# A change to a kernel

A Trainium2 kernel in raw Bass. Each change is traced through the code before it is run; then its result is given, and at the end why.

## The inputs

From the reference program:

~~~python
D_MODEL = 1024
BATCH = 1
SEQ = 512
DEPTH = 1
N_META = 16
D_MIX = D_MODEL
D_SC = D_MIX // 2
D_CF = D_MIX - D_SC
N_GROUPS_SC = 8
N_GROUPS_CF = 8
SC_WIDTH = 3
CF_WIDTH = 31
D_IN = 3 * D_SC + 2 * D_CF
PEER_HEADS = 8
PEER_N_KEYS = 128
PEER_N_EXPERTS = PEER_N_KEYS * PEER_N_KEYS
PEER_D_KEY = 256
PEER_D_HALF = PEER_D_KEY // 2
PEER_TOPK = 16
PEER_CHUNK = 256
EPS = 1e-6
FFN_HIDDEN = 2816
FFN_RESIDUAL_WEIGHT = 0.5
MLA_HEADS = 8
MLA_NOPE_DIM = 64
MLA_ROPE_DIM = 32
MLA_V_DIM = 64
Q_LORA_RANK = 192
KV_LORA_RANK = 128
ROPE_THETA = 10000.0
MAX_POS_OFFSET = 1024
FOX_HEADS = 8
FOX_HEAD_DIM = 64
FOX_WIDTH = FOX_HEADS * FOX_HEAD_DIM
FOX_BF_MIN = 1.0
FOX_BF_MAX = 6.0
MLA_WIDTH = MLA_HEADS * MLA_V_DIM
Q_BLOCK = 128
RMS_EPS = 1e-6
IN_SPLIT_SIZES = (Q_LORA_RANK, KV_LORA_RANK, MLA_ROPE_DIM,
                  FOX_WIDTH, FOX_WIDTH, FOX_WIDTH, FOX_HEADS,
                  D_MODEL, D_MODEL)
IN_WIDTH = sum(IN_SPLIT_SIZES)
_drawn_inputs = setup_inputs
def setup_inputs(seed=0):
    out = dict(first_inputs(seed))
    for name, value in second_inputs(seed + 1).items():
        if name != "x":
            out[name + "_2"] = value
    return out
def setup_inputs(seed=0):
    import zlib
    import numpy as np
    out = dict(_drawn_inputs(seed))
    spreads = {}
    factors = {'cf_ln_b': 2.936,
     'out_norm_g_sc': 3.05,
     'out_norm_g_cf': 2.974,
     'norm_ffn_g': 2.762,
     'ffn1_norm_2': 6.613,
     'mix_norm_2': 8.0,
     'mla_q_lat_norm_2': 8.0,
     'mla_kv_lat_norm_2': 8.0,
     'mla_q_nope_gain_2': 8.0,
     'mla_q_rope_gain_2': 8.0,
     'mla_k_nope_gain_2': 8.0,
     'mla_k_rope_gain_2': 8.0,
     'fox_q_gain_2': 8.0,
     'fox_k_gain_2': 8.0,
     'b_gate_2': 38.303,
     'ffn2_norm_2': 19.834}
    for name, (base, spread) in spreads.items():
        noise = np.random.default_rng([zlib.crc32(name.encode()), seed]).standard_normal(out[name].shape)
        drawn = base * np.exp(spread * noise) if base else spread * noise
        out[name] = __import__('jax').numpy.asarray(drawn.astype(out[name].dtype))
    for name, factor in factors.items():
        out[name] = (out[name] * factor).astype(out[name].dtype)
    return out
~~~

## The kernel

This version passes the check below. Parts that the changes do not touch are left out, as marked.

~~~python
from contextlib import ExitStack
import numpy as np
import concourse.bass as bass
from concourse import mybir
P = 128
F = mybir.dt.float32
U = mybir.dt.uint32
I32 = mybir.dt.int32
R = mybir.dt.float32r
BF = mybir.dt.bfloat16
ALU = mybir.AluOpType
ACT = mybir.ActivationFunctionType
X = mybir.AxisListType.X
EPS = 1e-6
D = 1024
NT = 4
NEG = -3.0e38
C0 = 0.7978845608028654
MAGIC = 12582912.0
TWO_PI = 6.283185307179586
C1 = 6.28125
C2 = float(np.float32(round((TWO_PI - C1) * 2 ** 22) / 2 ** 22))
C3 = float(np.float32(TWO_PI - C1 - C2))
ROWS = {}
COLS = {}
def lay(table, items):
    at = 0
    for name, n in items:
        table[name] = (at, n)
        at += n
    return at
NROW = lay(ROWS, [("g_ffn", 1024), ("g_fin", 1024), ("qr", 32), ("kr", 32), ("bf", 8), ("inv", 16), ("iota", 16)])
NCOL = lay(COLS, [("g_mix", 8), ("sc", 12), ("cf", 124), ("cf_b", 4), ("ln_g", 4), ("ln_b", 4), ("g_sc", 4),
                  ("g_cf", 4), ("g_f1", 8), ("g_m2", 8), ("g_ql", 2), ("g_kv", 1), ("bg", 16), ("g_f2", 8),
                  ("fq", 1), ("fk", 1), ("mq", 1), ("mk", 1), ("g_fc", 8)])
CHUNKS = {}
NCHUNK = lay(CHUNKS, [("cf", 4), ("sc", 4), ("bg", 2), ("wout", 4), ("wq", 8), ("keys", 1), ("f1", 22), ("d1", 12),
                      ("lat", 2), ("fqkv", 6), ("gate", 8), ("qb", 1), ("kvb", 1), ("br", 4), ("wo", 4),
                      ("f2", 22), ("d2", 12)])
CHUNKS["wr"] = (CHUNKS["wq"][0], 8)
def chain_order(p):
    def ffn(f, d):
        return [((f, i, p), 2048) for i in range(22)] + [((d, i, p), 1024 if i % 6 == 5 else 2048) for i in range(12)]
    return (ffn("f1", "d1") + [(("lat", i, p), 4 * 360) for i in range(2)]
            + [(("fqkv", i, p), 2048) for i in range(6)] + [(("gate", 0, p), 2048)]
# ... lines 46 to 51 stand in the diff
ORDER = ([(k, 2048) for k in [("wq", 2), ("sc", 0), ("sc", 1), ("sc", 2), ("wq", 3), ("sc", 3), ("bg", 0), ("wq", 4),
                              ("bg", 1), ("wq", 5), ("wout", 0), ("wout", 2), ("wq", 6), ("wq", 7), ("wout", 1), ("wout", 3)]]
         + [(("wr", i), 2048) for i in range(8)] + chain_order("A") + chain_order("B"))
SPLIT_LATE = ("f1", "d1", "lat", "fqkv", "gate", "br", "wo", "f2", "d2")
def is_split(key):
    return key[0] in SPLIT_LATE and key[2] == "B"
class Chunk:
    def __init__(self, i, key, n, s):
        self.i, self.key, self.n, self.s, self.slot = i, key, n, s, i % 3
        self.landed = 16 * (i // 3 + 2)
W = {}
SPLITS = []
for _i, (_key, _n) in enumerate(ORDER):
    W[_key] = Chunk(_i, _key, _n, len(SPLITS) if is_split(_key) else None)
    if is_split(_key):
        SPLITS.append(W[_key])
EARLY = 0
NPAIR = 7
PAIRS = 512
HALF = 256
START_ROW = 264
PACE = ((64, 3.95), (25, 3.4), (28, 2.1), (36, 3.05), (22, 2.8), (64, 3.95), (PAIRS, 2.6))
def clock(row):
    at, left = 0.0, row - START_ROW
    if left < 0:
        return 2.6 * left
    for n, us in PACE:
        if left <= n:
            break
        at, left = at + n * us, left - n
    return at + left * us
LAST_ON_PE = PAIRS - 7
ON_PE = [i < HALF + 8 or LAST_ON_PE <= i < PAIRS - 2 for i in range(PAIRS)]
SLOTS = 16
ROUTES = ([[n + 1] for n in range(9)] + [[10, 16], [11, 17], [12, 18], [13, 19], [14, 20], [15, 21], [22],
          [23, 24], [25, 26], [27], [28, 29], [30, 31]] + [[]] * 11)
ROUTE_AT = [0] * 32
# ... lines 89 to 97 left out
PIECES = [(name, c, j) for name, n in (("cf", 4), ("sc", 4), ("bg", 2)) for c in range(n) for j in range(2)]
# ... lines 99 to 103 left out
CALLS = [(0, 1, 2), (1, 1, NT), (2, 1, NT), (0, 2, NT)] + [(h, 1, NT) for h in range(3, 8)]
# ... lines 105 to 108 left out
        self.bank, self.before, self.nth, self.after, self.when = bank, before, nth, after, when
# ... lines 110 to 112 left out
    def add(self, stage, banks, us=0.0, told=True):
# ... lines 114 to 128 left out
def plan_banks():
    p = Plan()
    p.add("norm0", [0, 1] * 5)
    p.add("w0", [4, 5, 6, 7, 2, 3, 4, 5, 6, 7])
# ... lines 133 to 166 left out
    for x in "AB":
        p.at = 6
        def ffn(f):
# ... lines 170 to 173 left out
            else:
                for stage, n in (("up", 1), ("rate", 1), ("up", 21)):
# ... lines 176 to 234 left out
class Count:
    def __init__(self):
        self.n = 0
    def up(self):
        self.n += 1
        return 1
# ... lines 241 to 246 left out
def program(nc, x, meta, wts, uv, rows, cols, pos, ident, tri, mask, out):
    with ExitStack() as ctx:
        def sb(name, shape, dt=F):
            return ctx.enter_context(nc.sbuf_tensor(name, shape, dt))
        def sem(name):
            return ctx.enter_context(nc.semaphore(name))
        B = plan_banks().uses
        bank = [ctx.enter_context(nc.psum_tensor(f"bank{i}", [P, 512], F)) for i in range(8)]
        full = [sem(f"bank{i}_full") for i in range(8)]
        outs = [sem(f"bank{i}_out") for i in range(8)]
        resid = sb("resid", [P, NT, D])
        smalls = sb("smalls", [P, 1100])
        rowt = sb("rowt", [P, NROW])
        colt = sb("colt", [P, NCOL])
        idt = sb("idt", [P, P])
        trit = sb("trit", [P, P])
        onest = sb("onest", [P, P])
        ones1 = sb("ones1", [P, P])
        idb = sb("idb", [P, P], BF)
        maskb = sb("maskb", [P, P], BF)
        maskf = sb("maskf", [P, P])
        postt = sb("postt", [P, NT], I32)
        mh = sb("mh", [P, 8])
        base = -(-nc.sbuf_base // 64) * 64
        NA = (nc.sbuf_usable_end - base) // 4 // 16 * 16
        sb("arena", [P, (nc.sbuf_top - nc.sbuf_base) // 4 - 32])
        RAW = NA - 3 * 2048
        LOW = RAW - 2 * 4096
        def ar(name, off, n, dt=F):
            assert off + n <= NA
            return nc.alloc_sbuf_tensor_at(name, [P, n], dt, offset=base + 4 * off)[:]
        def row(name):
            a, n = ROWS[name]
            return rowt[:, a:a + n]
        def col(name, i, rows_=P):
            a, n = COLS[name]
            return colt[0:rows_, a + i:a + i + 1]
        at = [0]
        def small(n):
            at[0] += n
            assert at[0] <= 1100
            return smalls[:, at[0] - n:at[0]]
        w_in = [sem(f"weights_landed{i}") for i in range(3)]
        w_hi, w_lo, w_used = sem("weights_rounded"), sem("weights_split"), sem("weights_used")
        meta_in, const_in, late_in, keys_in = sem("meta_in"), sem("const_in"), sem("late_in"), sem("keys_in")
# ... lines 292 to 298 stand in the diff
        sq_wide, rt_wide, silu_cf = sem("wide_squared"), sem("wide_root"), sem("cf_silu")
        cen, nrm, y_rs = sem("cf_centred"), sem("y_scaled"), sem("y_rate")
        y_hi = sem("y_gained")
        sc_done = sem("sc_done")
        slots_in = [sem(f"first_landed{i}") for i in range(NPAIR)]
        masks = sem("masks_made")
        ft_hi, ft_lo, h_hi, h_lo = sem("rows_rounded"), sem("rows_split"), sem("hidden_rounded"), sem("hidden_split")
        yt_hi, mt_sum, mt_hi = sem("mixer_rounded"), sem("branches_added"), sem("branches_rounded")
        pairs_in = [sem(f"pair_landed{i}") for i in range(NPAIR)]
        dotted, diagd, v_used = sem("dotted"), sem("diag_made"), sem("v_used")
        routed, topped, expd = sem("routed"), sem("top_found"), sem("gates_exp")
        g_step = sem("gate_sum_inverted")
        gated, curved, weighed = sem("gates_ready"), sem("act_gelu"), sem("weighed")
        x2_done = sem("x2_done")
        fin_sq, fin_ms, fin_rs = sem("final_squared"), sem("final_mean"), sem("final_rate")
        added, silud = sem("row_added"), sem("hidden_silu")
        lf_a, lf_b, lf_c, c_made = sem("forget_sum"), sem("forget_abs"), sem("forget_log"), sem("forget_ready")
        angled, sined = sem("angle"), sem("sine")
        lat_sq, lat_ms, lat_rs, lat_scaled = sem("lat_squared"), sem("lat_mean"), sem("lat_rate"), sem("lat_scaled")
        hn_ms, hn_rs, kr_done = sem("head_mean"), sem("head_rate"), sem("key_rope_made")
        gains = sem("query_gains_scaled")
        ext_q, ext_k = sem("fq_extended"), sem("fk_extended")
        least, mixed = sem("row_least"), sem("mixed")
        qm_done = sem("mla_rows")
        m_add = sem("branch_sum")
        sig_done = sem("gates_sigmoid")
        rates_ok, rate_diag, h_scaled = sem("rates_ready"), sem("rate_diag"), sem("hidden_scaled")
        wbufs = [ar(f"raw{i}", RAW + 2048 * i, 2048) for i in range(3)]
        hbufs = [ar(f"half{i}", LOW + 4096 * i, 4096, R).rearrange("p (s n) -> p s n", s=2) for i in range(2)]
        nss, nqs, nrs = small(25), small(25), small(25)
        hrs = small(4)
        MISC, CHAIN, PAIR = 2048, 3584, RAW - 2048 * NPAIR
        S0, S1 = PAIR - 8192, PAIR - 6144
        pair = [ar(f"pair{i}", PAIR + 2048 * i, 2048) for i in range(NPAIR)]
        wq0, wq1 = ar("wq_first", CHAIN, 2048), ar("wq_second", 0, 2048)
        def by_tap(name, at_, n):
            return ar(name, at_, 4 * n).rearrange("p (c t) -> p c t", c=4)
        XT0 = ar("xt0", S0, 8 * TILE0_TOKENS).rearrange("p (k t) -> p k t", k=8)
        upad0, zpad0 = by_tap("upad0", S0 + 1152, 174), by_tap("zpad0", CHAIN + 10240, 146)
        YT0 = ar("yt0", CHAIN + 11264, 1024).rearrange("p (k t) -> p k t", k=8)
# ... lines 339 to 344 stand in the diff
        YTR = ar("yt_rest", S1, 8 * REST).rearrange("p (k t) -> p k t", k=8)
        upadr, zpadr = by_tap("upad_rest", S1 + 3072, 30 + REST), by_tap("zpad_rest", 0, 2 + REST)
        WIDE = S1 + 3072 + 4 * (30 + REST)
        tmpr = [ar(f"factor{i}", CHAIN + 8704 + REST * i, REST) for i in range(2)]
        wide_ms = [ar(f"wide_ms{i}", a, 512) for i, a in enumerate((WIDE, WIDE + 512, CHAIN + 9472))]
        wide_var = [ar(f"wide_var{i}", a, REST) for i, a in enumerate((WIDE, WIDE + REST, CHAIN + 9472, CHAIN + 9472 + REST))]
        rstdr = ar("rstd_rest", WIDE + 1024, REST)
        assert WIDE + 1024 + REST <= PAIR
        yms, yrs, warm = small(8), small(8), small(1)
        S = ar("scores", S0, 8192).rearrange("p (t g n) -> p t g n", t=4, g=16)
        HN = [ar(f"hn{t}", a, 1024) for t, a in enumerate((CHAIN + 10240, CHAIN + 10240, 0, 1024))]
        HD = [[ar(f"hd{t}{j}", a + 1024 * j, 1024) for j in range(2)] for t, a in enumerate((CHAIN, S0))]
        HT = ar("ht", CHAIN + 4096, 4096).rearrange("p (t k n) -> p t k n", t=4, k=8)
        QS = [ar(f"qs{i}", CHAIN + 8192 + 256 * i, 256) for i in range(2)]
        QT = [ar(f"qt{i}", CHAIN + 8192 + 1024 * i, 1024).rearrange("p (s t) -> p s t", s=2) for i in range(2)]
        kbuf = ar("keys", CHAIN + 2048, 2048)
        kv_ = kbuf.rearrange("p (g n) -> p g n", g=16)
        diag = [ar(f"diag{i}", CHAIN + 11264 + 128 * i, 128) for i in range(8)]
        assert CHAIN + 12288 + 288 <= S0
        misc = [MISC]
        def scratch(name, n, dt=F):
            misc[0] += n
            return ar(name, misc[0] - n, n, dt)
        cand, ohb = scratch("cand", 256), scratch("ohb", 512)
        vals = scratch("vals", 32).rearrange("p (s k) -> p s k", s=2)
        idu = scratch("idu", 32, U).rearrange("p (s k) -> p s k", s=2)
        pu = scratch("pu", 16, U)
        pu2 = scratch("pu2", 32, U).rearrange("p (s n) -> p s n", s=2)
        ef = scratch("ef", 32).rearrange("p (s n) -> p s n", s=2)
        gat = scratch("gat", 16 * SLOTS).rearrange("p (b n) -> p b n", b=SLOTS)
        idx = scratch("idx", 16 * SLOTS, U).rearrange("p (b n) -> p b n", b=SLOTS)
        sm = scratch("sm", 4 * SLOTS).rearrange("p (b n) -> p b n", b=SLOTS)
        assert misc[0] <= CHAIN
        actv, cact, sact, hgate = (small(8) for _ in range(4))
        tact, wgt, minus = small(8), small(8), small(1)
        LAYER = CHAIN + 6144
        assert LAYER + 12544 <= PAIR - 2048 + 2 * 256
        KFT = {x: ar(f"kft{x}", a, 2048).rearrange("p (h t) -> p h t", h=8) for x, a in zip("AB", (CHAIN, PAIR))}
        KMT = {x: ar(f"kmt{x}", a + 2048, 2048).rearrange("p (h t) -> p h t", h=8) for x, a in zip("AB", (CHAIN, PAIR))}
        VV = {x: ar(f"vv{x}", a + 4096, 1024).rearrange("p (t n) -> p t n", t=2) for x, a in zip("AB", (CHAIN, PAIR))}
        VM = {x: ar(f"vm{x}", a + 5120, 1024).rearrange("p (t n) -> p t n", t=2) for x, a in zip("AB", (CHAIN, PAIR))}
# ... lines 386 to 416 left out
        assert MISC + 512 + 1024 <= CHAIN and PAIR + 6144 <= LOW
        FTS = {"1": [FT2[0], ar("ft_early", LAYER + 10752, 8 * HALF, R).rearrange("p (k t) -> p k t", k=8)], "m": FT2, "2": parted("ft_late", CHAIN, CHAIN + 2048, 8)}
# ... lines 419 to 454 left out
        def taken(e, stage, n):
            b = B[stage, n]
            e.wait_ge(outs[b.bank], b.after)
# ... lines 458 to 475 left out
        def loads(e):
# ... lines 477 to 487 left out
            def first(n):
                (name, k), place, slot = FIRST_LOADS[n]
                if name == "wout":
                    filled(e, "w0", n - 6)
# ... lines 492 to 499 left out
            e.dma_start(colt[:], cols).then_inc(const_in, 16)
# ... lines 501 to 507 left out
            for dst, src in ((onest, ident[1]), (ones1, ident[2]), (trit, tri), (maskf, mask), (rowt, rows),
                             (postt, pos)):
                e.dma_start(dst[:], src).then_inc(late_in, 16)
# ... lines 511 to 530 left out
        def products(e):
# ... lines 532 to 561 left out
            def tile0_in(n):
                name = FIRST_LOADS[n][0][0]
                w = first_weights(n).rearrange("p (k n) -> p k n", k=8)
                a, b_ = (16, TILE0_TOKENS) if name == "bg" else (0, TILE0_TOKENS)
                o, done = fresh("w0", n)
                for j in range(2):
                    for kt in range(8):
                        ins = mm(o[:, j * (b_ - a):(j + 1) * (b_ - a)], w[:, kt, j * P:(j + 1) * P], XT0[:, kt, a:b_],
# ... lines 570 to 575 left out
            def rest_in(n, part):
                name, c, j = PIECES[n]
                if name == "cf":
# ... lines 579 to 654 left out
            e.wait_ge(taps_done, 4)
            colsum("mean", 0, [YT0[:, 4 + ct, :] for ct in range(4)], P)
# ... lines 657 to 660 left out
            y_out("ysc", 0, first_weights(10).rearrange("p (k n) -> p k n", k=4), lambda k: YT0[:, k, :], 0)
            e.wait_ge(sq_wide, 2)
            mean_squares("ms", 0, [wide0[1]])
            y_out("ysc", 1, first_weights(11).rearrange("p (k n) -> p k n", k=4), lambda k: YT0[:, k, :], 0)
# ... lines 665 to 667 left out
            y_out("ycf", 0, first_weights(12).rearrange("p (k n) -> p k n", k=4), lambda k: YT0[:, k, :], 4)
            y_out("ycf", 1, first_weights(13).rearrange("p (k n) -> p k n", k=4), lambda k: YT0[:, k, :], 4)
# ... lines 670 to 707 left out
            def later():
                yield MEAN
                e.wait_ge(taps_done, 8)
# ... lines 711 to 730 left out
            def call(c):
                h, a, b_ = CALLS[c]
                n = (b_ - a) * P
                yield CALL_ROW[c]
                for t in range(a, b_):
# ... lines 736 to 738 left out
                for s in range(2):
                    o, done = fresh("q3", 2 * c + s)
                    for kt in range(8):
                        if kt % 4 == 0:
                            yield CALL_ROW[c] + (4 * s + kt // 2 if n > P else 0)
                        ins = mm(o[:, 0:n].rearrange("p (t n) -> p t n", n=P), w[:, kt, s * P:(s + 1) * P], HT[:, a:b_, kt, :],
# ... lines 745 to 747 left out
                for s in range(2):
                    taken(e, "q3", 2 * c + s)
                    o, done = fresh("S3", 2 * c + s)
                    for t in range(b_ - a):
# ... lines 752 to 859 left out
            def rates_out(k):
                o, done = fresh("rate" + k + "B", 0)
# ... lines 862 to 1045 left out
        def vector(e):
            vs_ = Count()
            def mine():
                e.wait_ge(v_step, vs_.n)
            def tt(o, a, b, op):
                return e.tensor_tensor(o, a, b, op)
            def ts(o, a, s1, s2, op0, op1=None):
                return e.tensor_scalar(o, a, s1, None, op0) if op1 is None else e.tensor_scalar(o, a, s1, s2, op0, op1)
            def stt(o, a, s, b, op0, op1):
                return e.scalar_tensor_tensor(out=o, in0=a, scalar=s, in1=b, op0=op0, op1=op1)
            def mean_of(k, i, n=P):
                c = NORMS[k] + i
                e.wait_ge(n_sq, c + 1)
                ts(nqs[0:n, c:c + 1], nss[0:n, c:c + 1], 1.0 / D, EPS, ALU.mult, ALU.add).then_inc(n_ms, 1)
            def split(s, steps=(0, 1)):
                if s is not None:
                    c = SPLITS[s]
                    for m in steps:
                        cut = slice(m * c.n // 2, (m + 1) * c.n // 2)
                        e.wait_ge(w_hi, 2 * s + m + 1)
                        tt(half(s)[:, 1, cut], wbufs[c.slot][:, cut], half(s)[:, 0, cut].bitcast(F),
                           ALU.subtract).then_inc(w_lo, 1)
            def tile_in(i, n, off):
                ga = COLS["g_mix"][0]
                for q in range(2):
                    o, out_ = filled(e, "norm0", 2 * i + q)
                    pv = o[:].rearrange("p (j n) -> p j n", j=4)[:, :, 0:n]
                    gv = colt[:, ga + 4 * q:ga + 4 * q + 4].unsqueeze(2).to_broadcast([P, 4, n])
                    tt(XT0[:, 4 * q:4 * q + 4, off:off + n], pv, gv, ALU.mult).then_inc(out_, 1)
            def conv(dst, src, wname, k, ct, base_, n, nth, after_):
                w0, last = COLS[wname][0] + ct * k, 0
                for j in range(1, k):
                    if j == 1:
                        e.wait_ge(first_tap, nth)
                    else:
                        e.wait_ge(v_step, last)
                    ins = stt(dst, src[:, ct, base_ + j:base_ + j + n], colt[:, w0 + j:w0 + j + 1], dst, ALU.mult, ALU.add)
                    if j == k - 1:
                        ins.then_inc(after_, 1)
                    else:
# ... lines 1086 to 1091 stand in the diff
                return tt(dst, o[:, a:b_], tmp0[(nth - 1) % 2], ALU.mult).then_inc(out_, 1)
            e.memset(mh[:], -0.5).then_inc(padded, 1)
            e.memset(upad0[:, :, 0:30], 0.0).then_inc(padded, 1)
            e.memset(zpad0[:, :, 0:2], 0.0).then_inc(padded, 1)
            e.memset(minus, -1.0).then_inc(padded, 1)
            e.memset(warm, 1.0).then_inc(padded, 1)
            e.wait_ge(const_in, 32)
            tt(id2, idt[:, 0:64], idt[:, 64:128], ALU.add).then_inc(masks, 1)
            mean_of(0, 0, 16)
            mean_of(0, 1)
# ... lines 1102 to 1108 stand in the diff
                    for g in (a, b_):
                        if g is not None and n and next(taps0[g], 0) is None:
                            n -= 1
                    if n == before:
                        return
            factored("w0", 0, upad0[:, 0, 30:30 + T], 1, 0, T)
            weave(10, 0)
            factored("w0", 1, upad0[:, 1, 30:30 + T], 2, 0, T)
            weave(14, 0, 1)
            factored("w0", 2, upad0[:, 2, 30:30 + T], 3, 0, T)
            weave(16, 0, 1)
            factored("w0", 3, upad0[:, 3, 30:30 + T], 4, 0, T)
            weave(16, 1, 2)
            mean_of(0, 2)
            factored("w0", 4, zpad0[:, 0, 2:2 + T], 5, T, 2 * T)
            weave(8, 1, 2)
            mean_of(0, 3)
            weave(8, 1, 2)
            factored("w0", 5, zpad0[:, 1, 2:2 + T], 6, T, 2 * T)
            weave(8, 2, 3)
            mean_of(0, 4)
            taken(e, "w0", 3)
            e.tensor_copy(upadr[:, :, 0:30], upad0[:, :, 144:174]).then_inc(heads_kept, 1)
            weave(8, 2, 3)
            factored("w0", 6, zpad0[:, 2, 2:2 + T], 7, T, 2 * T)
            weave(16, 2, 3)
            factored("w0", 7, zpad0[:, 3, 2:2 + T], 8, T, 2 * T)
            weave(99, 2, 3)
            weave(99, 0, 1)
            taken(e, "w0", 7)
            e.tensor_copy(zkept, zpad0[:, :, 144:146]).then_inc(v_step, vs_.up())
            zkept_at = vs_.n
            convs = [conv(YT0[:, ct, :], zpad0, "sc", 3, ct, 16, P, 5 + ct, sc_done) for ct in range(4)]
            for _ in range(2):
                for g in convs:
                    next(g)
            def centred(i, dst, n):
                o, out_ = filled(e, "mean", i)
                tt(dst, dst, o[:, 0:n].unsqueeze(1).to_broadcast([P, 4, n]), ALU.subtract).then_inc(out_, 1)
            def gated_y(stage, n, cols_, dst, nth, inc=True):
                o, out_ = filled(e, stage, n)
                e.wait_ge(sc_done, nth)
                ins = tt(dst, dst, o[:, cols_], ALU.mult)
                if inc:
                    ins.then_inc(out_, 1)
            centred(0, YT0[:, 4:8, :], P)
            for ct in range(4):
                gated_y("w0", 8 + ct // 2, slice(ct % 2 * P, ct % 2 * P + P), YT0[:, ct, :], ct + 1, ct % 2)
            def y_mean(stage, n, a, b_):
                o, out_ = filled(e, stage, n)
                ts(yms[:, a:b_], o[:, 0:b_ - a], 1.0, EPS, ALU.mult, ALU.add).then_inc(out_, 1)
            def add_tile(stage, n, t, h, scale=None, after=None):
                o, out_ = filled(e, stage, n)
                r = resid[:, t, h * 512:(h + 1) * 512]
                if after is not None:
                    taken(e, stage, after)
                if scale is None:
                    tt(r, o[:], r, ALU.add).then_inc(out_, 1)
                else:
                    stt(r, o[:], scale, r, ALU.mult, ALU.add).then_inc(out_, 1)
            def variance(i, dst, n):
                o, out_ = filled(e, "var", i)
                ts(dst, o[:, 0:n], 1.0, EPS, ALU.mult, ALU.add).then_inc(out_, 1)
            def spread(i, dst, rate_, n):
                e.wait_ge(rt_wide, i + 1)
                e.reciprocal(rate_, rate_).then_inc(v_step, vs_.up())
                mine()
                tt(dst, dst, rate_.unsqueeze(1).to_broadcast([P, 4, n]), ALU.mult).then_inc(nrm, 1)
            taps = [conv(YTR[:, 4 + ct, :], upadr, "cf", 31, ct, 0, REST, 9 + ct, taps_done) for ct in range(4)]
# ... lines 1178 to 1192 left out
            spread(0, YT0[:, 4:8, :], rstd0, P)
# ... lines 1194 to 1202 left out
            def normed_in(k, gname):
                stage = "norm" + k if k[0] != "m" else "norm_" + k
                ga = COLS[gname][0]
# ... lines 1206 to 1208 left out
                for n in range(4):
# ... lines 1210 to 1212 left out
                    gv = colt[:, ga + 4 * q:ga + 4 * q + 4].unsqueeze(2).to_broadcast([P, 4, P])
                    tt(FT[:, 4 * q:4 * q + 4, i * P:(i + 1) * P], four(o[:]), gv, ALU.mult).then_inc(out_, 1)
            def turned_gained(k, i, gname, tmps, qs=(0, 1)):
                stage, ga = "norm" + k if k[0] != "m" else "norm_" + k, COLS[gname][0]
                for q in qs:
                    n = 2 * i + q
                    o, out_ = filled(e, stage, n)
                    gv = colt[:, ga + 4 * q:ga + 4 * q + 4].unsqueeze(2).to_broadcast([P, 4, P])
# ... lines 1221 to 1258 left out
            def second_ffn(f):
# ... lines 1260 to 1264 left out
                taken(e, f"rate{f}B", 0)
# ... lines 1266 to 1287 left out
            def turned_angle(shift):
                ts(KI, ANG, 1.0 / TWO_PI, shift, ALU.mult, ALU.add).then_inc(v_step, vs_.up())
                mine()
                ts(KI, KI, MAGIC, None, ALU.add).then_inc(v_step, vs_.up())
                mine()
                ts(KI, KI, MAGIC, None, ALU.subtract).then_inc(v_step, vs_.up())
                mine()
                stt(RR, KI, -C1, ANG, ALU.mult, ALU.add).then_inc(v_step, vs_.up())
                mine()
                stt(RR, KI, -C2, RR, ALU.mult, ALU.add).then_inc(v_step, vs_.up())
                mine()
                stt(RR, KI, -C3, RR, ALU.mult, ALU.add).then_inc(v_step, vs_.up())
                mine()
                if shift:
                    ts(RR, RR, TWO_PI / 4, None, ALU.add).then_inc(v_step, vs_.up())
                    mine()
                ts(RR, RR, 3.1415925, -3.1415925, ALU.min, ALU.max).then_inc(angled, 1)
            def positions(c):
                if c == 4:
                    e.tensor_copy(PF, postt[:]).then_inc(v_step, vs_.up())
                    mine()
                    tt(ANG, PF.unsqueeze(2).to_broadcast([P, 4, 16]), row("inv").unsqueeze(1).to_broadcast([P, 4, 16]),
                       ALU.mult).then_inc(v_step, vs_.up())
                    mine()
# ... lines 1312 to 1315 left out
                if c == 12:
                    e.wait_ge(sined, 2)
                    for dst, src, q in ((ANG, COS, 0), (SG1, SIN, 0), (RR, COS, 1), (KI, SIN, 1)):
                        g = row("qr")[:, 16 * q:16 * q + 16].unsqueeze(1).to_broadcast([P, 4, 16])
                        tt(dst, src, g, ALU.mult).then_inc(v_step, vs_.up())
# ... lines 1321 to 1325 left out
            def head_means(parts, tmp, src):
                tt(tmp, src, src, ALU.mult).then_inc(v_step, vs_.up())
                mine()
                for a, b_ in parts:
                    ss, _, _ = place(heads[0] + parts.index((a, b_)))
                    e.tensor_reduce(ss, tmp[:, :, a:b_], X, ALU.add).then_inc(v_step, vs_.up())
                mine()
                for a, b_ in parts:
                    ss, q, _ = place(heads[0])
                    heads[0] += 1
                    ts(q, ss, 1.0 / (b_ - a), EPS, ALU.mult, ALU.add).then_inc(hn_ms, 1)
            def head_scaled(dst, n):
# ... lines 1338 to 1340 left out
                return tt(dst, dst, r.unsqueeze(2).to_broadcast([P, 8, n]), ALU.mult)
# ... lines 1342 to 1346 left out
            def extend(which, p, signal):
                c, o, v_ = (64, 65, -1.0) if which == "fq" else (65, 64, 1.0)
                mine()
# ... lines 1350 to 1353 left out
            def rope(dst, src, k, tables, tmp):
                c1, s1, c2, s2 = (x.unsqueeze(1).to_broadcast([P, k, 16]) for x in tables)
                a, b_, c_, d_ = (tmp[:, i * k * 16:(i + 1) * k * 16].rearrange("p (h n) -> p h n", h=k)
                                 for i in range(4))
                x1, x2 = src[:, :, 0:16], src[:, :, 16:32]
                mine()
                tt(a, x1, c1, ALU.mult).then_inc(v_step, vs_.up())
                tt(b_, x2, s2, ALU.mult).then_inc(v_step, vs_.up())
                tt(c_, x2, c2, ALU.mult).then_inc(v_step, vs_.up())
                tt(d_, x1, s1, ALU.mult).then_inc(v_step, vs_.up())
                mine()
                tt(dst[:, :, 0:16], a, b_, ALU.subtract).then_inc(v_step, vs_.up())
                return tt(dst[:, :, 16:32], c_, d_, ALU.add)
            def prepared(p, n):
# ... lines 1368 to 1377 left out
                if n in (4 + later, 15 + later):
                    mine()
# ... lines 1380 to 1388 left out
            def gate_scaled(c):
# ... lines 1390 to 1392 left out
                for piece in SIGS["B"]:
                    n = piece.shape[1] // HALF
                    if 0 <= first - at < n:
                        dst = piece[:, (first - at) * HALF:(first - at + 2) * HALF]
                    at += n
                tt(dst.rearrange("p (j t) -> p j t", j=2), o[:].rearrange("p (j t) -> p j t", j=2),
                   RATE["m"].unsqueeze(1).to_broadcast([P, 2, HALF]), ALU.mult).then_inc(out_, 1)
            def attention(p):
                t0, nth = T0[p], NTH[p]
                for n in range(38):
# ... lines 1403 to 1429 left out
                    if 0 <= r < 32 and r % 8 == 7:
# ... lines 1431 to 1433 left out
                        mine()
# ... lines 1435 to 1440 left out
            def chain(p):
# ... lines 1442 to 1477 left out
                mine()
# ... lines 1479 to 1484 left out
                for i in range(2):
# ... lines 1486 to 1490 left out
                    stt(KR[:, t, :], LAT[:, i, 320:352], qr_[:, 8 + t:9 + t], row("kr"), ALU.mult,
# ... lines 1492 to 1564 left out
                if p == "A":
                    ga, gb = COLS["g_fc"][0], COLS["g_f1"][0]
                    tt(colt[:, ga:ga + 8], colt[:, ga:ga + 8], colt[:, gb:gb + 8], ALU.mult).then_inc(v_step, vs_.up())
# ... lines 1568 to 1570 left out
                    mine()
# ... lines 1572 to 1574 left out
            def scaled_row(c, t, dst, gname):
                return stt(dst, resid[:, t, :], nrs[:, c:c + 1], row(gname), ALU.mult, ALU.mult)
# ... lines 1577 to 1594 left out
            def rest():
# ... lines 1596 to 1598 left out
                for ct, due in enumerate((24, 32, 36, 42)):
# ... lines 1600 to 1602 left out
                    for _ in conv(YTR[:, ct, :], zpadr, "sc", 3, ct, 0, REST, 13 + ct, sc_done):
# ... lines 1604 to 1635 left out
            def top16(dst, di, src, after=None):
                e.max(dst[:, 0:8], src).then_inc(v_step, vs_.up())
                yield
                mine()
                e.max_index(di[:, 0:8], dst[:, 0:8], src).then_inc(v_step, vs_.up())
                yield
                mine()
                e.match_replace(src, dst[:, 0:8], src, NEG).then_inc(v_step, vs_.up())
                yield
                mine()
                e.max(dst[:, 8:16], src).then_inc(v_step, vs_.up())
                yield
                mine()
                ins = e.max_index(di[:, 8:16], dst[:, 8:16], src)
# ... lines 1650 to 1658 left out
            def route(n):
# ... lines 1660 to 1666 left out
                for s in range(2):
                    mine()
                    yield from top16(vals[:, s, :], idu[:, s, :], S[:, t_, 2 * h + s, :])
                mine()
# ... lines 1671 to 1673 left out
                mine()
# ... lines 1675 to 1682 left out
                mine()
# ... lines 1684 to 1687 left out
                mine()
                tt(oh, oh, idu.unsqueeze(2).to_broadcast([P, 2, 16, 16]), ALU.mult).then_inc(v_step, vs_.up())
                yield
                mine()
                e.tensor_reduce(ef, oh, X, ALU.add).then_inc(v_step, vs_.up())
                yield
                mine()
                if n < SLOTS:
                    if n >= 2:
                        taken(e, "perm", 2 * n - 4)
                    stt(ixf[n % 2], ef[:, 0, :], 128.0, ef[:, 1, :], ALU.mult, ALU.add).then_inc(routed, 1)
                else:
                    stt(idx[:, r, :], ef[:, 0, :], 128.0, ef[:, 1, :], ALU.mult, ALU.add).then_inc(routed, 1)
# ... lines 1701 to 1713 left out
            def add_row(i):
# ... lines 1715 to 1718 left out
                stt(r, pair[i % NPAIR][:, 1024:2048], wgt[:, i % 8:i % 8 + 1], r, ALU.mult, ALU.add).then_inc(added, 1)
# ... lines 1720 to 1790 left out
            mine()
# ... lines 1792 to 1794 left out
        def scalar(e):
            ss = Count()
# ... lines 1797 to 1831 left out
            def factor(n):
                o, _ = filled(e, "w0", n)
                if n >= 2:
                    taken(e, "w0", n - 2)
                a, f = (TILE0_TOKENS, ACT.Sigmoid) if n < 4 else (0, ACT.Copy)
                act(tmp0[n % 2], o[:, a:a + TILE0_TOKENS], f).then_inc(tmp_made, 1)
            def tap(dst, src, wname, k, ct, bias, base_, n):
                w0 = COLS[wname][0] + ct * k
                w, s = colt[:, w0:w0 + 1], src[:, ct, base_:base_ + n]
                if bias is None:
                    act(dst, s, ACT.Copy, scale=w).then_inc(first_tap, 1)
                else:
                    act(dst, s, ACT.Identity, scale=w, bias=bias).then_inc(first_tap, 1)
            def cf_tap(ct):
                taken(e, "w0", ct)
                tap(YT0[:, 4 + ct, :], upad0, "cf", 31, ct, col("cf_b", ct), 16, P)
            def sc_tap(ct):
                taken(e, "w0", 4 + ct)
                tap(YT0[:, ct, :], zpad0, "sc", 3, ct, None, 16, P)
# ... lines 1851 to 1869 left out
            act(warm, warm, ACT.Sqrt).then_inc(s_step, ss.up())
            def gained(dst, gname, ct):
                act(dst, dst, ACT.Copy, scale=col(gname, ct)).then_inc(y_hi, 1)
# ... lines 1873 to 1875 left out
            act(wide0[0].rearrange("p (c n) -> p c n", c=4), YT0[:, 4:8, :], ACT.Square).then_inc(sq_wide, 1)
            for n in (8, 9):
                taken(e, "w0", n)
            act(wide0[1].rearrange("p (c n) -> p c n", c=4), YT0[:, 0:4, :], ACT.Square).then_inc(sq_wide, 1)
            e.wait_ge(sq_wide, 2)
            for ct in range(4):
                gained(YT0[:, ct, :], "g_sc", ct)
            taken(e, "var", 0)
            act(rstd0, rstd0, ACT.Sqrt).then_inc(rt_wide, 1)
            e.wait_ge(s_step, ss.n)
            act(warm, warm, ACT.Silu).then_inc(s_step, ss.up())
            e.wait_ge(nrm, 1)
            for ct in range(4):
                act(YT0[:, 4 + ct, :], YT0[:, 4 + ct, :], ACT.Silu, scale=col("ln_g", ct), bias=col("ln_b", ct)).then_inc(silu_cf, 1)
            filled(e, "ms", 0)
            e.wait_ge(silu_cf, 4)
            act(wide0[1].rearrange("p (c n) -> p c n", c=4), YT0[:, 4:8, :], ACT.Square).then_inc(sq_wide, 1)
            e.wait_ge(sq_wide, 3)
            for ct in range(4):
                gained(YT0[:, 4 + ct, :], "g_cf", ct)
# ... lines 1896 to 1900 left out
            def rest_tap(ct):
                taken(e, "R", 2 * ct)
                e.wait_ge(heads_kept, 1)
                tap(YTR[:, 4 + ct, :], upadr, "cf", 31, ct, col("cf_b", ct), 0, REST)
# ... lines 1905 to 1937 left out
            def rates_in(k):
                o, out_ = filled(e, "rate" + k + "B", 0)
# ... lines 1940 to 1980 left out
            def heads_out(stage, n0, n, dst, i, gain):
                for q in range(2):
                    o, out_ = filled(e, stage, n0 + q)
                    act(dst[0:n, 4 * q:4 * q + 4, i * P:(i + 1) * P], o[0:n, :].rearrange("p (j t) -> p j t", j=4),
                        ACT.Copy, scale=col(gain, 0, n)).then_inc(out_, 1)
            def prepared(p, n):
# ... lines 1987 to 1993 left out
                if n in (4, 15):
                    i = n // 15
                    e.wait_ge(kr_done, 2 * (NTH[p] + 1))
                    for h in range(2):
# ... lines 1998 to 2000 left out
                        act(d[:, :, 64:96], KR2[:, T0[p] + i, :].unsqueeze(1).to_broadcast([P, 4, 32]),
                            ACT.Copy).then_inc(s_step, ss.up())
                        act(VM[p][:, i, h * 256:(h + 1) * 256].rearrange("p (h n) -> p h n", h=4), src[:, :, 64:128],
                            ACT.Copy).then_inc(s_step, ss.up())
# ... lines 2005 to 2009 left out
            def gate_in(p, c):
                o, out_ = filled(e, "gate" + p, c)
                act(SIG[p][2 * c], o[:, 0:HALF], ACT.Identity, bias=col("bg", 2 * c)).then_inc(s_step, ss.up())
                act(SIG[p][2 * c + 1], o[:, HALF:2 * HALF], ACT.Identity, bias=col("bg", 2 * c + 1)).then_inc(out_, 1)
            def second_sigmoids(a, b_):
                e.wait_ge(s_step, ss.n)
                for x in range(a, b_):
# ... lines 2017 to 2061 left out
            def chain(p):
# ... lines 2063 to 2095 left out
                def forgets():
# ... lines 2097 to 2099 left out
                    act(LB[:, two], LA[:, two], ACT.Exp, scale=-1.0).then_inc(s_step, ss.up())
                    e.wait_ge(s_step, ss.n)
# ... lines 2102 to 2104 left out
                for i in range(2):
# ... lines 2106 to 2109 left out
                    act(TMP[:, 0:192], LAT[:, i, 0:192], ACT.Square, accum_out=qs[:, t:t + 1]).then_inc(s_step, ss.up())
                    act(TMP[:, 192:320], LAT[:, i, 192:320], ACT.Square,
                        accum_out=qs[:, 4 + t:5 + t]).then_inc(s_step, ss.up())
# ... lines 2113 to 2136 left out
                for i in range(2):
# ... lines 2138 to 2140 left out
                    act(QLT[:, 0, sl], o[:, 0:P], ACT.Copy, scale=col("g_ql", 0)).then_inc(s_step, ss.up())
                    act(QLT[0:64, 1, sl], o[0:64, P:2 * P], ACT.Copy, scale=col("g_ql", 1, 64)).then_inc(s_step, ss.up())
# ... lines 2143 to 2147 left out
                e.wait_ge(s_step, ss.n)
# ... lines 2149 to 2202 left out
            def call(c):
                h, a, b_ = CALLS[c]
                n = (b_ - a) * P
# ... lines 2206 to 2209 left out
                for s in range(2):
                    yield CALL_ROW[c] + (9 + s if n > P else 3)
                    o, out_ = filled(e, "S3", 2 * c + s)
                    act(S[:, a:b_, 2 * h + s, :], o[:, 0:n].rearrange("p (t n) -> p t n", t=b_ - a), ACT.Copy).then_inc(out_, 1)
# ... lines 2214 to 2286 left out
            def gates(n):
                r = n % SLOTS
                e.wait_ge(topped, RANK[n] + 1)
                act(sm[:, r, 0:1], gat[:, r, 0:1], ACT.Copy, scale=-1.0).then_inc(s_step, ss.up())
                e.wait_ge(s_step, ss.n)
# ... lines 2292 to 2316 left out
            gates(0)
            first, strands = Paced(chain("A")), (Paced(heads()), Paced(rest()), Paced(calls()))
            for n in range(32):
                for k in range(16):
                    i, j = 16 * n + k, (16 * n + k) % 8
                    weigh(i)
                    if ON_PE[i]:
                        if i >= 8:
                            row_used(e, i - 8)
                        e.wait_ge(weighed, i + 1)
                        if i < HALF:
                            act(diag[j][:, 0:64], id2, ACT.Copy, scale=wgt[:, j:j + 1]).then_inc(diagd, 1)
                        else:
                            act((diag if i < LAST_ON_PE else late_diag)[j], idt[:], ACT.Copy, scale=wgt[:, j:j + 1]).then_inc(diagd, 1)
                    for r, row_ in TOP_ROW.items():
                        if row_ == i:
                            gates(r)
                    if k == (7 if n == 8 else 2) and n and n % 8 == 0:
                        final_row(n // 8 - 1)
                    for strand in strands:
                        strand.until(i)
                    first.until(clock(i))
                    if i == PAIRS - 3:
                        row_used(e, PAIRS - 5)
                        rounded(EARLY)
            first.until(1e9)
            final_row(NT - 1)
            turned_first("1B", 1, nearly)
            rounded(EARLY + 1)
            e.wait_ge(x2_done, NT)
            squared("1B", 1, resid[:, 3, :], frow[1])
            rates_spread("1B")
            for _ in chain("B"):
                pass
        def pool(e):
            def rate(k, i, n=P):
                c = NORMS[k] + i
# ... lines 2354 to 2361 stand in the diff
            y_rate("ms", 0, 0, 1)
            y_rate("mc", 0, 4, 5)
            def rates(k):
                for i in range(2):
                    yield when("norm" + k if k[0] != "m" else "norm_" + k, 0) - 16.0
                    rate(k, i)
            def chain(p):
                t0, nth = T0[p], NTH[p]
                def head_rate(j):
                    e.wait_ge(hn_ms, j + 1)
                    e.tensor_tensor(sm8[(3 * j + 2) % 12], sm8[(3 * j + 1) % 12], mh[:], ALU.pow).then_inc(hn_rs, 1)
                if p == "A":
                    yield from rates("1" + p)
                else:
                    rate("1B", 1)
                yield from rates("m" + p)
                for j, k in enumerate((t0, 4 + t0, 8 + t0)):
                    yield when("fq" + p, 0)
                    e.wait_ge(lat_ms, 3 * nth + j + 1)
                    e.tensor_tensor(qr_[:, k:k + 2], qi_[:, k:k + 2], mh[:, 0:2], ALU.pow).then_inc(lat_rs, 1)
                for j, (which, i) in enumerate((("fq", 0), ("fq", 1), ("fk", 0), ("fk", 1))):
                    yield when(which + p, i) + 3.0
                    head_rate(10 * nth + j)
                for j, n in enumerate((2, 2, 5, 13, 13, 16)):
                    yield when("look" + p, n)
                    head_rate(10 * nth + 4 + j)
                yield from rates("2" + p)
                if p == "A":
                    yield clock(505)
                    rate("1B", 0)
            rate("hn", 0)
            def final_rate(t):
                c = FINAL + t
                e.wait_ge(fin_ms, t + 1)
                e.tensor_tensor(nrs[:, c:c + 1], nqs[:, c:c + 1], mh[:, 0:1], ALU.pow).then_inc(fin_rs, 1)
            def gates(n):
# ... lines 2398 to 2402 left out
            def rest():
                yield 70
                y_rate("ms", 1, 1, 4)
                for stage, t, due in (("m", 1, 97), ("m", 2, 101), ("s", 1, 102), ("m", 3, 105), ("s", 2, 106), ("s", 3, 110)):
# ... lines 2407 to 2409 left out
                    else:
                        rate("hn", t)
# ... lines 2412 to 2414 left out
            for i in range(PAIRS):
# ... lines 2416 to 2428 left out
                elif i < 6:
                    filled(e, "w0", 4 + i)
# ... lines 2431 to 2460 left out
def arrange(i):
# ... lines 2462 to 2464 left out
    def put(name, k, block):
        kt = -(-block.shape[0] // P)
        dst = w[CHUNKS[name][0] + k]
        for j in range(kt):
            b = block[j * P:(j + 1) * P]
            dst[0:b.shape[0], j * b.shape[1]:(j + 1) * b.shape[1]] = b
    wi = a["w_in"][0]
    for c in range(4):
        s = slice(c * P, (c + 1) * P)
        put("cf", c, np.concatenate([wi[:, 1536:2048][:, s], wi[:, 2048:2560][:, s]], 1))
# ... lines 2475 to 2511 left out
    def putc(name, v):
        at, m = COLS[name]
# ... lines 2514 to 2519 left out
    for name, v in (("sc", a["sc_conv_w"][0]), ("cf", a["cf_conv_w"][0])):
# ... lines 2521 to 2523 left out
    at = COLS["g_ql"][0]
    cols[:, at] = ql[0:P]
    cols[0:64, at + 1] = ql[P:192]
    for name, k in (("fq", "fox_q_gain_2"), ("fk", "fox_k_gain_2"), ("mq", "mla_q_nope_gain_2"), ("mk", "mla_k_nope_gain_2")):
        cols[:, COLS[name][0]] = 1.0
        cols[0:64, COLS[name][0]] = a[k][0]
# ... lines 2530 to 2551 left out
~~~

## The check

Each version is built for the chip and then run in the instruction-level simulator with its race detector on. The run must end, and the outputs must be finite and agree with the reference within bounds. A version can fail by a data race, a semaphore race, a deadlock, NaN or inf, wrong values, a read of memory that it has not written, or a refusal by the build. The simulator fills memory that was never written with NaN and refuses most reads of bytes that still belong to an earlier tile. The race detector takes semaphore waits and drains, with what follows from them, as order. Queue order serves between TensorE's matmuls and transposes, except in the row-tile case below; on another engine it does not order a compute instruction's write after an earlier compute instruction's read, whatever the distance. It also counts as data races, when nothing orders them, two engines on one PSUM bank and 32-partition quadrant, reads included; two matmuls from different row tiles of one tiling mode into one bank and quadrant; and two Pool instructions in which different Q7 cores both read or both write the same 16 partitions, the cores being counted from each operand's start partition. A wait on an engine's compute instruction covers its earlier compute instructions. Most reads of SBUF or PSUM bytes last written under another tensor's name are refused, padding included.

## Change 1, to the kernel above

~~~diff
--- before.py
+++ after.py
@@ -46,6 +46,7 @@
             + [(("qb", 0, p), 1536), (("kvb", 0, p), 1024)] + [(("gate", i, p), 2048) for i in range(1, 8)] + [(("br", i, p), 2048) for i in range(4)]
             + [(("wo", i, p), 2048) for i in range(4)] + ffn("f2", "d2"))
 TILE0_TOKENS, REST = 144, 384
+SHARED = 11
 FIRST_LOADS = ([(("cf", 0), "pair", 6)] + [(("cf", 1 + i), "raw", i) for i in range(3)] + [(("sc", i), "pair", i) for i in range(4)]
                + [(("bg", i), "pair", 4 + i) for i in range(2)]
                + [(("wout", k), "pair", i) for i, k in enumerate((0, 2, 1, 3))])
@@ -292,7 +293,7 @@
         wq0_in, wq1_in = sem("first_head_landed"), sem("second_head_landed")
         x_in = [sem(f"x{i}_in") for i in range(NT)]
         stored = sem("stored")
-        v_step, s_step = sem("vector_step"), sem("scalar_step")
+        v_step, s_step, p_step, p_taps = sem("vector_step"), sem("scalar_step"), sem("pool_tap"), sem("pool_taps_summed")
         n_sq, n_ms, n_rs, n_row = sem("norm_squared"), sem("norm_mean"), sem("norm_rate"), sem("norm_row")
         padded, first_tap, taps_done = sem("padded"), sem("first_tap"), sem("conv_done")
         tmp_made, heads_kept = sem("factor_made"), sem("conv_heads_kept")
@@ -339,6 +340,7 @@
         tmp0 = [ar(f"factor0{i}", CHAIN + 12288 + 144 * i, 144) for i in range(2)]
         wide0 = [ar(f"wide0{i}", a, 512) for i, a in enumerate((CHAIN + 8192, CHAIN + 9472))]
         rstd0 = ar("rstd0", CHAIN + 9984, 128)
+        pool_sum, pool_term = (ar(f"pool_taps{i}", CHAIN + 4096 + P * i, P) for i in range(2))
         h0, sqb0 = ar("h0", S1, 1024), ar("sq0", S1 + 3072, 1024)
         hs = [ar(f"hs{i}", S1 + 1024 + 1024 * i, 1024) for i in range(2)]
         XTR = ar("xt_rest", CHAIN + 5120, 8 * REST).rearrange("p (k t) -> p k t", k=8)
@@ -1086,6 +1088,20 @@
                         ins.then_inc(v_step, vs_.up())
                         last = vs_.n
                     yield
+            def shared_conv():
+                dst, w0, last = YT0[:, 5, :], COLS["cf"][0] + 31, 0
+                for j in range(1, SHARED):
+                    if j == 1:
+                        e.wait_ge(first_tap, 2)
+                    else:
+                        e.wait_ge(v_step, last)
+                    stt(dst, upad0[:, 1, 16 + j:16 + j + P], colt[:, w0 + j:w0 + j + 1], dst, ALU.mult, ALU.add).then_inc(v_step, vs_.up())
+                    last = vs_.n
+                    yield
+                e.wait_ge(p_taps, 1)
+                e.wait_ge(v_step, last)
+                tt(dst, dst, pool_sum, ALU.add).then_inc(taps_done, 1)
+                yield
             def factored(stage, n, dst, nth, a, b_):
                 o, out_ = filled(e, stage, n)
                 e.wait_ge(tmp_made, nth)
@@ -1102,7 +1118,7 @@
             tile_in(0, 16, 0)
             tile_in(1, P, 16)
             T = TILE0_TOKENS
-            taps0 = [conv(YT0[:, 4 + ct, :], upad0, "cf", 31, ct, 16, P, ct + 1, taps_done) for ct in range(4)]
+            taps0 = [conv(YT0[:, 4 + ct, :], upad0, "cf", 31, ct, 16, P, ct + 1, taps_done) if ct != 1 else shared_conv() for ct in range(4)]
             def weave(n, a, b_=None):
                 while n:
                     before = n
@@ -2354,8 +2370,28 @@
                 e.wait_ge(n_ms, c + 1)
                 e.tensor_tensor(nrs[0:n, c:c + 1], nqs[0:n, c:c + 1], mh[0:n, 0:1], ALU.pow).then_inc(n_rs, 1)
             e.wait_ge(padded, 1)
-            for i in range(5):
+            p_made = Count()
+            def shared_taps(a, b_):
+                w0 = COLS["cf"][0] + 31
+                for j in range(a, b_):
+                    dst = pool_sum if j == SHARED else pool_term
+                    if j > SHARED + 1:
+                        e.wait_ge(p_step, p_made.n)
+                    e.tensor_scalar(dst, upad0[:, 1, 16 + j:16 + j + P], colt[:, w0 + j:w0 + j + 1], 1.0, ALU.mult, ALU.mult).then_inc(p_step, p_made.up())
+                    if j > SHARED:
+                        e.wait_ge(p_step, p_made.n)
+                        ins = e.tensor_tensor(pool_sum, pool_sum, pool_term, ALU.add)
+                        if j == 30:
+                            ins.then_inc(p_taps, 1)
+                        else:
+                            ins.then_inc(p_step, p_made.up())
+            for i in range(2):
                 rate(0, i, P if i else 16)
+            taken(e, "w0", 1)
+            shared_taps(SHARED, 18)
+            for i, (a, b_) in zip((2, 3, 4), ((18, 22), (22, 26), (26, 31))):
+                rate(0, i)
+                shared_taps(a, b_)
             def y_rate(stage, n, a, b_):
                 taken(e, stage, n)
                 e.tensor_tensor(yrs[:, a:b_], yms[:, a:b_], mh[:, a:b_], ALU.pow).then_inc(y_rs, 1)
~~~

### Trace

1. The diff, hunk by hunk.
 - `SHARED = 11`: a constant, the first tap of the "cf" convolution that moves.
 - Semaphores: `p_step` ("pool_tap") and `p_taps` ("pool_taps_summed") are new beside `v_step` and `s_step`.
 - Arena: `pool_sum` at CHAIN+4096 and `pool_term` at CHAIN+4224, 128 fp32 words each.
 - Vector: `shared_conv()` does taps 1..10 of channel tile 1 into `YT0[:, 5, :]`, waits for `p_taps`, adds `pool_sum`, increments `taps_done`.
 - `taps0[1]` becomes `shared_conv()`; 0, 2 and 3 stay `conv`.
 - Pool: the loop `rate(0, 0..4)` is broken up. `rate(0,0)`, `rate(0,1)`, then `taken(e, "w0", 1)` and taps 11..17, then `rate(0,2)` with 18..21, `rate(0,3)` with 22..25, `rate(0,4)` with 26..30.

2. Arena placement. `pool_sum` and `pool_term` cover CHAIN+4096 to CHAIN+4352. Printed neighbours: `wq_first` ends at CHAIN+2048, `keys` at CHAIN+4096, `xt_rest` starts at CHAIN+5120, `wide00` at CHAIN+8192. `HT` starts at CHAIN+4096 and its tile 0 covers the new bytes. Can an `HT` write meet the vector's read of `pool_sum`? That read increments `taps_done`. TensorE waits `taps_done` 4 before `colsum("mean", 0, ...)`, whose result leads on to the y outputs and the residual of tile 0, from which `HT` tile 0 should come. The writer of `HT` itself stands in omitted lines, but the printed chain points to an ordered reuse. No space is added at the end of the arena.

3. Pool reads of `upad0[:, 1, 16+j : 16+j+128]`. For j = 11 that is columns 27..154, for j = 30 columns 46..173; the row has 174. Columns 30..173 are written by `factored("w0", 1, upad0[:, 1, 30:30 + T], ...)`, which increments the bank's `outs`. `taken(e, "w0", 1)` waits for that. Columns 27..29 come from the second memset, while Pool waits only `padded` 1; is that ordered? The memset precedes `factored` on VectorE, and a wait on a compute instruction covers its engine's earlier compute instructions. VectorE also waited `const_in` 32 before, so `colt` is covered too. Closed.

4. Pool's own chain. j = 11: `tensor_scalar` into `pool_sum`, `p_step` 1. j = 12: into `pool_term`, `p_step` 2; wait 2; `pool_sum += pool_term`, `p_step` 3. j = 13: wait 3 before `pool_term` is overwritten, which covers the read of it; then 4, wait 4, add, 5. j = 17: wait 11, then 12, wait 12, add, 13. j = 18 waits 13. At j = 30 the add increments `p_taps` once. Every reuse is behind a wait. The operands are all SBUF fp32, which GPSIMD may touch; the Trainium skill's page on the GPSIMD engine bars it only from PSUM.

5. Vector's side of the chain. `first_tap` 2 waits for ScalarE's start value of tile 1, as `conv` did with `nth` = 2. Each `stt` waits the previous `v_step`. `taps_done` still receives one increment for this tile, so `taps_done` 4 stays reachable in count.

6. When does VectorE meet `e.wait_ge(p_taps, 1)`? `shared_conv` yields after each of j = 1..10, ten times; the eleventh `next` issues the wait on `p_taps` and the add. Counting `weave`, where each `next` returning None takes one from n:
 - `weave(10, 0)`: generator 0 at 10, generator 1 at 0.
 - `weave(14, 0, 1)`, after `factored` 1: seven rounds, 17 and 7.
 - `weave(16, 0, 1)`, after `factored` 2: rounds give 18/8, 19/9, 20/10, and in the fourth round 21/11. The eleventh step of `shared_conv` falls here.
So the wait for `p_taps` stands in VectorE's stream before `factored("w0", 3, ...)`, before `weave(16, 1, 2)` and before `mean_of(0, 2)`.

7. What does `p_taps` need? It is incremented only by the add at j == 30, inside `shared_taps(26, 31)`. Pool's stream before it: `rate(0, 2)`, `shared_taps(18, 22)`, `rate(0, 3)`, `shared_taps(22, 26)`, `rate(0, 4)`. Each `rate` starts with `e.wait_ge(n_ms, c + 1)` where `c = NORMS[k] + i`. For i = 2 this is the count made by `mean_of(0, 2)`, which uses the same `c = NORMS[k] + i` and ends with `.then_inc(n_ms, 1)`. VectorE has issued only `mean_of(0, 0)` and `mean_of(0, 1)` by then.

8. Could the engines get around this? VectorE's queue is strict FIFO by the Trainium skill's page on TensorE (queue depths), and a wait on its stream holds back what follows, so `mean_of(0, 2)` cannot pass the wait on `p_taps`. Pool's `rate(0, 2)` likewise stands before taps 18..30. Could another increment meet `n_ms` 3? In the printed code, `mean_of` makes the means, one increment per c in order; any other source for c = 2 would itself break the pairing with `nqs`. The cycle is:
 - VectorE: waits `p_taps` >= 1, with `mean_of(0, 2)` behind it.
 - Pool: waits `n_ms` >= 3 (taking `NORMS[0]` as 0), with the add at j = 30 behind it.
Both waits stay unsatisfied on any timing, since the order is fixed by program text.

9. Is anything met before that? Pool runs `rate(0,0)`, `rate(0,1)` and taps 11..17; step 4 orders these. VectorE runs ten taps on `YT0[:, 5, :]`, and `pool_sum` is not yet read by it. Prior use of CHAIN+4096..4352 in omitted lines could matter only to a write, and no printed access overlaps in this phase. No race or unwritten read shows up ahead of the stall.

10. Weighing. The sharing arithmetic, bounds and semaphores inside Pool hold. The fault is the placement: the sum is demanded in the fourth round of `weave(16, 0, 1)`, while Pool spreads its taps behind the rates of tiles 2, 3 and 4, whose means VectorE produces only later. This holds on every schedule. The run is expected to stop with VectorE and Pool waiting on each other.

Verdict before the run: it deadlocks (chance of passing: 2 in 100).

### Result

The version deadlocked.

~~~text
DeadlockException: Deadlock detected!
simulate(): machine quiescent with 18 timeline(s) still parked — deadlock:
  core 0 I-15132: parked on SemWait { wait: SyncWait { sync_type: semaphore, id: 115, ant_name: Some("bank7_out"), wait_mode: sem_ge_imm, wait_value: Some(1), wait_reg: None }, receive_overhead_ns: 8 }
  core 0 I-21969: parked on SemWait { wait: SyncWait { sync_type: semaphore, id: 138, ant_name: Some("norm_mean"), wait_mode: sem_ge_imm, wait_value: Some(3), wait_reg: None }, receive_overhead_ns: 35 }
[cut]
~~~

## Trying a fix

Step 8 found it. The norm_mean wait for 3 is Pool's rate(0, 2); bank7_out at 1 likely awaits VectorE's withheld factored("w0", 3, ...). The rest is cut. The p_taps wait must follow mean_of(0, 4) and precede centred(0, ...); moving it there keeps Pool's spread of taps.

~~~diff
--- before.py
+++ after.py
@@ -1099,8 +1099,4 @@
                     last = vs_.n
                     yield
-                e.wait_ge(p_taps, 1)
-                e.wait_ge(v_step, last)
-                tt(dst, dst, pool_sum, ALU.add).then_inc(taps_done, 1)
-                yield
             def factored(stage, n, dst, nth, a, b_):
                 o, out_ = filled(e, stage, n)
@@ -1152,4 +1148,7 @@
             weave(99, 2, 3)
             weave(99, 0, 1)
+            e.wait_ge(p_taps, 1)
+            mine()
+            tt(YT0[:, 5, :], YT0[:, 5, :], pool_sum, ALU.add).then_inc(taps_done, 1)
             taken(e, "w0", 7)
             e.tensor_copy(zkept, zpad0[:, :, 144:146]).then_inc(v_step, vs_.up())
~~~

VectorE now issues all five means before it waits for p_taps, so Pool can pass each rate and reach tap 30. The wait on v_step covers the ten VectorE taps, and taps_done still gets four increments before the mean product needs them. Tile 1 now finishes last; an omitted wait for fewer than four would notice that. Omitted users of the arena bytes at CHAIN+4096 are the other risk, and neither looks likely. Chance of passing: 87 in 100.

The patched version passed the check.

The pass confirms that the cycle is gone and that no second fault appears in the simulator; the patched version was not run on a chip. The patch cures the fault. `mine()` also waits for later steps of the other channel tiles, a little more order than the tenth tap needs. Channel tile 1 gives up its early finish. Running all of Pool's taps before `rate(0, 2)` would also break the cycle, untested, at the price of their spread between the rates. That `bank7_out` awaits `factored("w0", 3, ...)` rests partly on left-out lines.

## Why change 1 failed

The rule comes from the code: a wait may not stand ahead of an instruction that its own increment needs. Before the change, `conv` did all 30 later taps of each tile on VectorE and waited on nothing from Pool, so Pool could wait for the means without holding them back. A chip would hang too, since each engine follows its stream in order and the Trainium skill's page on debugging hangs names unsatisfiable waits as a cause; not run.

The trace in hindsight. The trace's forecast was right. Steps 6, 7 and 8 decided it, and they hold. Step 8 took `NORMS[0]` as 0, though its line is left out; the parked wait for 3 agrees with that. Step 2 rested on left-out lines for the writer of `HT`; the patched version keeps the same arena places, and its pass settles this for the simulator only.

To carry over. When part of a woven generator's work moves to another engine, count at which call the join wait is issued, and check that no increment the helper needs first comes from an instruction behind that wait.
